# A change to a kernel

A Trainium2 kernel in Tile for eight cores. Each change is traced through the code before it is run; then its result is given, and at the end why.

## The inputs

From the reference program:

~~~python
D_MODEL = 2048
BATCH = 1
SEQ = 256
DEPTH = 1
CHUNK = 64
Q_BLOCK = 128
MIX_WIDTH = D_MODEL
MLA_HEADS = 8
MLA_Q_RANK = 512
MLA_KV_RANK = 256
MLA_NOPE_DIM = 128
MLA_ROPE_DIM = 64
MLA_V_DIM = 128
FOX_HEADS = 8
FOX_HEAD_DIM = 128
D_FF = 5632
MACARON_WEIGHT = 0.5
ROPE_THETA = 10000.0
EPS = 1e-6
N_MOD = 9
FOX_WIDTH = FOX_HEADS * FOX_HEAD_DIM
IN_SIZES = (MLA_Q_RANK, MLA_KV_RANK, MLA_ROPE_DIM, FOX_WIDTH, FOX_WIDTH, FOX_WIDTH, FOX_HEADS)
IN_WIDTH = sum(IN_SIZES)
IN_OFFSETS = tuple(int(v) for v in np.cumsum(IN_SIZES)[:-1])
kernel_name = "hybrid_mla_fox_macaron_adaln_block"
_drawn_inputs = setup_float32
def setup_float32(seed: int = 0) -> dict:
    key = jax.random.key(0)
    ks = jax.random.split(key, 32)
    f32 = jnp.float32
    L, D = DEPTH, D_MODEL
    def w(k, shape, fan_in, mult=1.0):
        return jax.random.normal(k, shape, f32) * (mult * fan_in ** -0.5)
    def gain(k, dim):
        return 1.0 + 0.05 * jax.random.normal(k, (L, dim), f32)
    return {
        "x": jax.random.normal(ks[0], (BATCH, SEQ, D), f32),
        "c": jax.random.normal(ks[1], (BATCH, D), f32),
        "w_ada": w(ks[2], (L, D, N_MOD * D), D, 0.5),
        "b_ada": 0.02 * jax.random.normal(ks[3], (L, N_MOD * D), f32),
        "g_ffn1_pre": gain(ks[4], D),
        "g_ffn1_post": gain(ks[5], D),
        "w1_gate": w(ks[6], (L, D, D_FF), D),
        "w1_up": w(ks[7], (L, D, D_FF), D),
        "w1_down": w(ks[8], (L, D_FF, D), D_FF),
        "g_mix_pre": gain(ks[9], D),
        "g_mix_post": gain(ks[10], D),
        "w_in": w(ks[11], (L, D, IN_WIDTH), D),
        "b_forget": jax.random.uniform(ks[12], (L, FOX_HEADS), f32, 1.0, 4.0),
        "g_q_a": gain(ks[13], MLA_Q_RANK),
        "w_uq": w(ks[14], (L, MLA_Q_RANK, MLA_HEADS * (MLA_NOPE_DIM + MLA_ROPE_DIM)), MLA_Q_RANK),
        "g_kv_a": gain(ks[15], MLA_KV_RANK),
        "w_ukv": w(ks[16], (L, MLA_KV_RANK, MLA_HEADS * (MLA_NOPE_DIM + MLA_V_DIM)), MLA_KV_RANK),
        "w_o": w(ks[17], (L, MIX_WIDTH, D), MIX_WIDTH),
        "g_ffn2_pre": gain(ks[18], D),
        "g_ffn2_post": gain(ks[19], D),
        "w2_gate": w(ks[20], (L, D, D_FF), D),
        "w2_up": w(ks[21], (L, D, D_FF), D),
        "w2_down": w(ks[22], (L, D_FF, D), D_FF),
    }
def setup_float32(seed=0):
    import zlib
    import numpy as np
    out = dict(_drawn_inputs(seed))
    spreads = {}
    factors = {'g_ffn1_pre': 5.306,
     'g_ffn1_post': 6.992,
     'g_mix_pre': 3.447,
     'g_mix_post': 3.882,
     'g_q_a': 8.0,
     'g_kv_a': 6.447,
     'g_ffn2_pre': 5.647,
     'g_ffn2_post': 8.0}
    for name, (base, spread) in spreads.items():
        noise = np.random.default_rng([zlib.crc32(name.encode()), seed]).standard_normal(out[name].shape)
        drawn = base * np.exp(spread * noise) if base else spread * noise
        out[name] = __import__('jax').numpy.asarray(drawn.astype(out[name].dtype))
    for name, factor in factors.items():
        out[name] = (out[name] * factor).astype(out[name].dtype)
    return out
def setup_inputs():
    return {k: jnp.asarray(v).astype(jnp.bfloat16) for k, v in setup_float32(0).items()}
~~~

## The kernel

This version passes the check below. Parts that the changes do not touch are left out, as marked.

~~~python
import math
import numpy as np
import ml_dtypes
import concourse.bass as bass
from concourse import mybir
F32 = mybir.dt.float32
BF = mybir.dt.bfloat16
FH = mybir.dt.float16
AF = mybir.ActivationFunctionType
OP = mybir.AluOpType
AX = mybir.AxisListType
P = 128
D = 2048
# ... lines 14 to 20 stand in the diff
    spec = {}
    for n in ("w1_gate", "w1_up", "w2_gate", "w2_up"):
        spec[n] = (None, None, a)
    for n in ("w1_down", "w2_down"):
        spec[n] = (None, a, None)
    return spec
def _consts():
    i = np.arange(P)
    ident = np.eye(P)
    chunk = np.where((i[None, :] // 64) <= (i[:, None] // 64), 0.0, NEG)
    causal = np.where(i[None, :] <= i[:, None], 0.0, NEG)
    cb = np.concatenate([ident, chunk, causal], axis=1).astype(ml_dtypes.bfloat16)
    s = -math.sqrt(128.0)
    tri = np.where(i[:, None] <= i[None, :], s, 0.0)
    u = np.concatenate([tri, np.full((P, P), s)], axis=1)
    half = 32
    inv = (np.float32(10000.0) ** (-np.arange(half, dtype=np.float32) / np.float32(half))).astype(np.float32)
    ang = np.arange(256, dtype=np.float32)[:, None] * inv[None, :]
    cos, sin = np.cos(ang).T, np.sin(ang).T
    c64 = np.concatenate([cos, cos], 0)
    s64 = np.concatenate([-sin, sin], 0)
# ... lines 42 to 47 stand in the diff
    G = [list(range(8))]
    cbn, cfn = _consts()
    cb_d = nc.inline_tensor(cbn, name="cb")
    cf_d = nc.inline_tensor(cfn, name="cf")
    import contextlib
    with contextlib.ExitStack() as st:
        sb = st.enter_context(tc.sbuf_pool(name="sb", bufs=1))
        wk = st.enter_context(tc.sbuf_pool(name="wk", bufs=2))
        wad = st.enter_context(tc.sbuf_pool(name="wad", bufs=6))
        w1p = st.enter_context(tc.sbuf_pool(name="w1p", bufs=1))
        pg = st.enter_context(tc.psum_pool(name="pg", bufs=3))
        py = st.enter_context(tc.psum_pool(name="py", bufs=2))
        ps = st.enter_context(tc.psum_pool(name="ps", bufs=3))
        def T(shape, dt, name):
            return sb.tile(shape, dt, name=name, tag=name)
        def W(shape, dt, name):
            return wk.tile(shape, dt, name=name, tag=name)
        def V(shape, dt, name):
            return w1p.tile(shape, dt, name=name, tag=name)
# ... lines 67 to 74 left out
            nc.scalar.activation(e[0:n, :], g, AF.Exp, scale=-1.0)
            nc.scalar.activation(e[0:n, :], e[0:n, :], AF.Ln, bias=1.0)
            nc.scalar.activation(e[0:n, :], e[0:n, :], AF.Exp, scale=-1.0)
            nc.vector.tensor_mul(e[0:n, :], e[0:n, :], g)
            nc.vector.tensor_mul(o, e[0:n, :], u)
# ... lines 80 to 92 stand in the diff
        def gather(dst, src, pattern):
            s = next(semi)
            i = cc.remote_dma_broadcast_einops(dst, src, remote_sem=s, repeat=pattern)
            cc.wait_inc(s, i, acquire=[dst])
        heavy = []
# ... lines 98 to 110 stand in the diff
        ident = cb[:, 0:P]
        identh_t = T([P, P], FH, "identh")
        nc.vector.tensor_copy(out=identh_t[:], in_=ident)
        identh = identh_t[:]
        chunkm = cb[:, P:2 * P]
        causalm = cb[:, 2 * P:3 * P]
        onesb_t = T([P, P], BF, "onesb")
        nc.vector.memset(onesb_t[:], 1.0)
        onesb = onesb_t[:]
        o256 = T([P, P], BF, "o256")
        nc.vector.memset(o256[:], 1.0 / 256)
        o512 = T([P, P], BF, "o512")
        nc.vector.memset(o512[:], 1.0 / 512)
        onesf_t = T([P, P], F32, "onesf")
        nc.vector.memset(onesf_t[:], 1.0)
        onesf = onesf_t[:]
# ... lines 127 to 132 stand in the diff
        for a in range(2):
            load(x_tok[a][:], ins["x"][0, a * P:(a + 1) * P, :])
        pid = nc.sync.partition_id()
        pidv = nc.vector.partition_id()
        for n, name in enumerate(names):
            nc.gpsimd.dma_start(out=par[16 + n * 16:32 + n * 16, :], in_=ins[name][0, :].rearrange("(k p) -> k p", p=P))
        def load_ada(j):
            tt = []
            for h in range(2):
                t = wad.tile([P, 8, 256], BF, name="wada", tag="wada")
                tt.append(t)
                for e in range(2):
                    r0 = h * 1024 + e * 512
                    src = ins["w_ada"][0, r0:r0 + 512, bass.ds(pid * 256 + j * D, 256)]
                    load(t[:, e * 4:(e + 1) * 4, :], src.rearrange("(k p) c -> p k c", p=P))
            return tt
        wa = {0: load_ada(0), 1: load_ada(1)}
        nc.sync.dma_start(out=bown[:].rearrange("j c p -> j (c p)"), in_=bv[:, bass.ds(pid * 256, 256)])
        wA = T([P, KD, 768], BF, "wA")
        wB = T([P, KD, 640], BF, "wB")
        wd = T([P, 6, D], BF, "wd")
        nc.gpsimd.memset(wd[64:128, 2, :], 0.0)
        hT = [T([P, 6, P], FH, f"hT{a}") for a in range(2)]
        for a in range(2):
            nc.gpsimd.memset(hT[a][64:128, 2, :], 0.0)
        def load_gu(pre, nm, c0, n, t, off, kp):
            src = ins[f"{pre}_{nm}"][0, :, c0:c0 + n].rearrange("(k p) c -> p k c", p=P)
            for k in range(0, KD, kp):
                load(t[:, k:k + kp, off:off + n], src[:, k:k + kp, :])
        def load_d(pre, g):
            c = slice(g * 512, (g + 1) * 512)
            src = ins[f"{pre}_down"]
            load(wd[:, 0:2, c], src[0, 0:256, c].rearrange("(f p) c -> p f c", p=P))
# ... lines 166 to 185 stand in the diff
        ce = T([P, 16], F32, "ce")
        nc.scalar.activation(ce[:], pT_ps[:, 0:16], AF.Exp, scale=-1.0)
        nc.vector.tensor_scalar(out=ce[:], in0=ce[:], scalar1=1.0, scalar2=None, op0=OP.add)
        nc.vector.reciprocal(out=ce[:], in_=ce[:])
        nc.vector.tensor_mul(cond[:], ce[:], pT_ps[:, 0:16])
        pT2 = ps.tile([P, 112], BF, name="pT2", tag="ps")
        nc.tensor.transpose(pT2[:, :], par[:, :], ident[0:112, 0:112])
# ... lines 193 to 195 left out
        def load_bias():
            bT = ps.tile([P, 2, 10], BF, name="bT", tag="ps")
            for c in range(2):
                nc.tensor.transpose(bT[:, c, 0:9], bown[:, c, :], ident[0:9, 0:9])
            nc.vector.tensor_copy(out=badaT[:].rearrange("p j c -> p c j"), in_=bT[:, :, 0:9])
        rope2 = cf[:, :]
        modown = {}
        def modvec(j):
            i = [i for i, v in enumerate(vsets) if j in v][0]
            if i not in modown:
                modown[i] = W([P, 2 * len(vsets[i])], F32, f"modown{i}")
            n = vsets[i].index(j)
            pm = ps.tile([P, 2], F32, name="pm", tag="ps")
            for c in range(2):
                for k in range(KD):
                    nc.tensor.matmul(pm[:, c:c + 1], lhsT=wa[j][k // 8][:, k % 8, c * P:(c + 1) * P],
                                     rhs=cond[:, k:k + 1], start=(k == 0), stop=(k == KD - 1))
# ... lines 213 to 215 left out
        def modsend(i):
            gather(modall[i][:], modown[i][:], "R p f -> S p R f")
        def mods(i):
            for j in vsets[i]:
                modvec(j)
            modsend(i)
        def mvec(j):
            for i, vs in enumerate(vsets):
                if j in vs:
                    n = vs.index(j)
                    return modall[i][:, :, 2 * n:2 * n + 2]
        def gain(i):
            return gains[:, i, :].rearrange("p (r c) -> p r c", c=2)
        def make_B(j_sc, gi, name):
            t = T([P, 8, 2], F32, name)
            nc.vector.scalar_tensor_tensor(out=t[:], in0=mvec(j_sc), scalar=1.0, in1=gain(gi), op0=OP.add, op1=OP.mult)
            return t[:].rearrange("p r c -> p (r c)")
        def make_A(j, gi, wgt, name):
            t = T([P, 8, 2], F32, name)
            nc.vector.scalar_tensor_tensor(out=t[:], in0=mvec(j), scalar=float(wgt), in1=gain(gi), op0=OP.mult, op1=OP.mult)
            return t[:].rearrange("p r c -> p (r c)")
        def make_S(j, name):
            t = T([P, 8, 2], F32, name)
            nc.vector.tensor_copy(out=t[:], in_=mvec(j))
            return t[:].rearrange("p r c -> p (r c)")
        xnT = [T([P, KD, P], FH, f"xnT{a}") for a in range(2)]
        h1 = xnT
        dgs = []
        for a in range(2):
            ss = W([P, 1], F32, "ss")
            junk = xnT[a][:].rearrange("p k t -> p (k t)").bitcast(BF)
            nc.scalar.activation(junk, x_tok[a][:], AF.Square, accum_out=ss[:])
            rs = W([P, 1], F32, "rs")
            rsqrt(rs[:], ss[:], 1.0 / D)
            dg = W([P, P], FH, "dg")
            nc.vector.tensor_scalar(out=dg[:], in0=ident, scalar1=rs[:], scalar2=None, op0=OP.mult)
            dgs.append(dg)
# ... lines 253 to 269 left out
        def own_xx():
            for a in range(2):
                sq = w1p.tile([P, 1, KD, 16], BF, name="xsq", tag="s3")
                nc.scalar.activation(sq[:, 0, :, :], xT[a][:], AF.Square)
                pst = colsums(sq[:], 1)
                nc.vector.tensor_copy(out=xx[a][:], in_=pst[:, 0, :])
        def warm(n):
            t = py.tile([P, 4, P], F32, name="warm", tag="yp")
            for _ in range(n):
                nc.tensor.matmul(t[:].rearrange("p a b -> p (a b)"), lhsT=ident, rhs=x_tok[0][:, 0:512], start=True, stop=True)
# ... lines 280 to 299 left out
        def gate_up(f, hk, a):
            t = pg.tile([P, 2, P], F32, name="gu", tag="gu")
            gu_mm(f, hk, t, 0)
            gu_mm(f, hk, t, 1)
            gu_act(f, a, t)
        def gate_up_split(f, hk, a):
            t = pg.tile([P, 2, P], F32, name="gu", tag="gu")
# ... lines 307 to 311 left out
        def gate_up2(hkf):
            tt = [pg.tile([P, 4, P], F32, name="gu2", tag="gu") for _ in range(2)]
            for a in range(2):
                for f in range(2):
                    gu_mm(f, hkf(a), tt[f][:, 2 * a:2 * a + 2, :], 0)
            for f in range(2):
                for a in range(2):
                    gu_mm(f, hkf(a), tt[f][:, 2 * a:2 * a + 2, :], 1)
                for a in range(2):
                    gu_act(f, a, tt[f][:, 2 * a:2 * a + 2, :])
        def gu_mm(f, hk, t, w):
            def mm(u, lf):
                for k in range(KD):
                    nc.tensor.matmul(t[:, u, :], lhsT=lf(k), rhs=hk(k), start=(k == 0), stop=(k == KD - 1))
            if f < 2:
                if w == 0:
                    mm(0, lambda k: wA[:, k, f * P:(f + 1) * P])
                else:
                    mm(1, lambda k: wB[:, k, f * P:(f + 1) * P])
            elif f == 2:
                if w == 0:
                    mm(0, lambda k: wA[:, k, 256:384])
            elif w == 0:
                mm(1, lambda k: wA[:, k, f * P:(f + 1) * P])
            else:
                mm(0, lambda k: wB[:, k, (f - 1) * P:f * P])
# ... lines 338 to 342 left out
        def proj_out(i, a, terms, fill=None, evac=None, step=2):
            ysend = wk.tile([P, 8, KD, 16], FH, name="ysend", tag="big4")
            for g in range(4):
                t = py.tile([P, 4, P], F32, name="yp", tag="yp")
                for jj in range(4):
                    dk = g * 4 + jj
                    for n, (lf, rhs) in enumerate(terms):
                        nc.tensor.matmul(t[:, jj, :], lhsT=lf(dk), rhs=rhs, start=(n == 0), stop=(n == len(terms) - 1))
                src = t[:].rearrange("p k (s t) -> p k s t", s=8)
                dst = ysend[:, :, g * 4:(g + 1) * 4, :].rearrange("p s k t -> p k s t")
                (evac or (nc.scalar.copy if g % 2 == 0 else nc.vector.tensor_copy))(out=dst, in_=src)
                if g % step == step - 1:
                    k0, k1 = (g + 1 - step) * 4, (g + 1) * 4
                    s = next(semi)
                    o = yrecv[i][a][:, :, k0 * 16:k1 * 16]
                    inc = cc.remote_dma_broadcast_einops(o, ysend[:, :, k0:k1, :].rearrange("p s k t -> p s (k t)"),
                                                         remote_sem=s, rearrange="R p S f -> S p R f")
                    cc.wait_inc(s, inc, acquire=[o])
                if fill:
                    fill(g)
            return yrecv[i][a]
        def go(g, n=1):
            for _ in range(n):
                next(g, None)
        def reduce_dve(yr):
            y = w1p.tile([P, KD, 16], F32, name="ysum", tag="xb")
            nc.vector.tensor_reduce(out=y[:].rearrange("p k t -> p (k t)"), in_=yr[:].rearrange("p r f -> p f r"),
                                    axis=AX.X, op=OP.add)
            return y
        def reduce(yr):
            yp = ps.tile([P, KD, 16], F32, name="ysum", tag="ps")
# ... lines 374 to 378 left out
        def bk(v):
            return v.unsqueeze(2).to_broadcast([P, KD, 16])
        def bt(v):
            return v.unsqueeze(1).to_broadcast([P, KD, 16])
        def colsums(sq, n):
            pst = ps.tile([P, n, 16], F32, name="pst", tag="ps")
            for k in range(KD):
                nc.tensor.matmul(pst[:], lhsT=onesb, rhs=sq[:, :, k, :], start=(k == 0), stop=(k == KD - 1))
            return pst
        def exchange(yr, a, A, B, S, i, after=None, dve=False):
            x, x2 = xT[a], xx[a]
            y = reduce_dve(yr) if dve else reduce(yr)
            s3 = V([P, 3, KD, 16], BF, "s3")
            t = V([P, KD, 16], F32, "yA")
            nc.scalar.activation(s3[:, 0, :, :], y[:], AF.Square)
            nc.vector.tensor_mul(t[:], y[:], bk(A))
            nc.scalar.activation(s3[:, 2, :, :], t[:], AF.Square)
            nc.vector.tensor_mul(s3[:, 1, :, :], x[:], t[:])
# ... lines 397 to 402 stand in the diff
            r = W([P, 16], F32, "r")
            rsqrt(r[:], pst[:, 0, :], 1.0 / D)
            u = W([P, 16], F32, "u")
            nc.vector.tensor_mul(u[:], pst[:, 2, :], r[:])
            nc.vector.scalar_tensor_tensor(out=u[:], in0=pst[:, 1, :], scalar=2.0, in1=u[:], op0=OP.mult, op1=OP.add)
            nc.vector.tensor_mul(u[:], u[:], r[:])
            nc.vector.tensor_add(x2[:], u[:], x2[:])
            r2 = W([P, 16], F32, "r2")
            rsqrt(r2[:], x2[:], 1.0 / D)
            nc.vector.tensor_mul(tb[:], tb[:], bt(r[:]))
            nc.vector.tensor_add(xb[:], xb[:], tb[:])
            nc.vector.tensor_mul(xb[:], xb[:], bt(r2[:]))
            ho = W([P, KD, 16], FH, "ho")
            last = nc.vector.tensor_add(ho[:], xb[:], bk(S() if callable(S) else S))
            gather(hall[i][a][:], ho[:].rearrange("p k t -> p (k t)"), "R p f -> S p R f")
            with tc.issue_after(last.ins):
                nc.vector.tensor_mul(t[:], t[:], bt(r[:]))
                nc.vector.tensor_add(x[:], x[:], t[:])
            if after:
                after(last.ins)
            yield
        def hk_of(i, a):
            v = hall[i][a][:].rearrange("p r (k t) -> p r k t", t=16)
            return lambda k: v[:, :, k, :]
# ... lines 427 to 510 stand in the diff
        def softmax_p(S, n, scale):
            w = n * P
            mx = W([P, 1], F32, "mx")
            nc.vector.reduce_max(out=mx[:], in_=S[:, 0:w], axis=AX.X)
            nm = W([P, 1], F32, "nm")
            nc.vector.tensor_scalar(out=nm[:], in0=mx[:], scalar1=-scale, scalar2=None, op0=OP.mult)
            pr = V([P, 256], F32, "pr")
            sm = W([P, 1], F32, "sm")
            nc.scalar.activation(pr[:, 0:w], S[:, 0:w], AF.Exp, bias=nm[:], scale=scale, accum_out=sm[:])
            rc = W([P, 1], F32, "rc")
            nc.vector.reciprocal(out=rc[:], in_=sm[:])
            pb = W([P, 256], FH, "pb")
            nc.vector.tensor_scalar(out=pb[:, 0:w], in0=pr[:, 0:w], scalar1=rc[:], scalar2=None, op0=OP.mult)
            return pb
        def attend(pb, n, vs):
            pt = ps.tile([P, 2, P], FH, name="pt", tag="ps")
            for b in range(n):
                nc.tensor.transpose(pt[:, b, :], pb[:, b * P:(b + 1) * P], identh)
            pT = V([P, 2, P], FH, "pT")
            nc.vector.tensor_copy(out=pT[:, 0:n, :], in_=pt[:, 0:n, :])
            po = ps.tile([P, P], F32, name="po", tag="ps")
            for b in range(n):
                nc.tensor.matmul(po[:], lhsT=vs[b], rhs=pT[:, b, :], start=(b == 0), stop=(b == n - 1))
            oT = W([P, P], FH, "oT")
            nc.scalar.copy(out=oT[:], in_=po[:])
            return oT
        def mixer_half(a):
            hk = hk_of(0, a)
            def projT(c0, n):
                t = pg.tile([P, 2, P], F32, name="gu", tag="gu")
                for k in range(KD):
                    nc.tensor.matmul(t[0:n, 0, :], lhsT=wi[:, k, c0:c0 + n], rhs=hk(k), start=(k == 0), stop=(k == KD - 1))
                return t
# ... lines 544 to 557 stand in the diff
            nc.vector.tensor_copy(out=vT[:], in_=t[:, 0, :])
            tv = ps.tile([P, P], FH, name="tv", tag="ps")
            nc.tensor.transpose(tv[:], vT[:], identh)
            v = T([P, P], FH, f"vf{a}")
            nc.vector.tensor_copy(out=v[:], in_=tv[:])
            vf.append(v)
            yield
            az = V([P, P], F32, "az")
            nc.scalar.activation(az[f96, :], z[f96, :], AF.Abs)
            nc.scalar.activation(az[f96, :], az[f96, :], AF.Exp, scale=-1.0)
            nc.scalar.activation(az[f96, :], az[f96, :], AF.Ln, bias=1.0)
            nc.vector.scalar_tensor_tensor(out=z[f96, :], in0=z[f96, :], scalar=0.0, in1=az[f96, :], op0=OP.min, op1=OP.subtract)
            nc.vector.tensor_scalar(out=z[f96, :], in0=z[f96, :], scalar1=-math.sqrt(128.0), scalar2=None, op0=OP.mult)
            ncum = T([P, P], F32, f"ncum{a}")
            nc.vector.tensor_tensor_scan(out=ncum[f96, :], data0=onesf[f96, :], data1=z[f96, :],
                                         initial=0.0 if a == 0 else nrow[0][f96, P - 1:P], op0=OP.mult, op1=OP.add)
            nrow.append(ncum)
            t = projT(128, 128)
            qf = V([P, P], FH, "qf")
            nc.scalar.copy(out=qf[:], in_=t[:, 0, :])
            yield
            t = projT(256, 128)
            kf = T([P, P], FH, f"kf{a}")
            nc.vector.tensor_copy(out=kf[:], in_=t[:, 0, :])
            kfT.append(kf)
            S = ps.tile([P, 256], F32, name="S", tag="ps")
            for b in range(a + 1):
                o = S[:, b * P:(b + 1) * P]
                nc.tensor.matmul(o, lhsT=qf[:], rhs=kfT[b][:], start=True, stop=False)
                if b == a:
                    nc.tensor.matmul(o, lhsT=ident, rhs=causalm, start=False, stop=False)
# ... lines 589 to 614 stand in the diff
            nc.vector.tensor_mul(rr[:], rope2[:, a * P:(a + 1) * P], r[:, P:2 * P])
            k_ = T([P, P], FH, f"kn{a}")
            nc.vector.tensor_mul(k_[:], t[:, 0, :], r[:, 0:P])
            kn.append(k_)
            v_ = T([P, P], FH, f"vm{a}")
            nc.scalar.activation(v_[:], t[:, 1, :], AF.Copy, scale=r[:, 2 * P:2 * P + 1])
            vm.append(v_)
            qm = V([P, P], FH, "qm")
            nc.vector.tensor_mul(qm[:], tq[:, 0, :], r[:, P:2 * P])
            rt = V([P, P], F32, "rt")
# ... lines 625 to 638 stand in the diff
            yield
            S = ps.tile([P, 256], F32, name="S", tag="ps")
            for b in range(a + 1):
                o = S[:, b * P:(b + 1) * P]
                nc.tensor.matmul(o, lhsT=qm[:], rhs=kn[b][:], start=True, stop=False)
                if b == a:
                    nc.tensor.matmul(o, lhsT=ident, rhs=chunkm, start=False, stop=False)
                nc.tensor.matmul(o, lhsT=qr[:], rhs=kr[b][:], start=False, stop=True)
            pbM = softmax_p(S, a + 1, SCM)
            yield
            oM = attend(pbM, a + 1, [t[:] for t in vm])
            yield
            yr2[a] = proj_out(1, a, [((lambda dk: wo[:, 0, dk * P:(dk + 1) * P]), oM[:]),
                                     ((lambda dk: wo[:, 1, dk * P:(dk + 1) * P]), oF[:])])
# ... lines 653 to 687 stand in the diff
            sq = V([P, 3, KD, 16], BF, "s3")
            yA = V([P, KD, 16], F32, "yA")
            if parts == 2:
                ys = reduce_dve(yr)
                nc.scalar.activation(sq[:, 0, :, :], ys[:], AF.Square)
                nc.vector.tensor_mul(yA[:], ys[:], bk(A3))
            else:
                ys = ps.tile([P, KD, 16], F32, name="ysum", tag="ps")
            pst = ps.tile([P, 16], F32, name="pst", tag="ps")
            for h in range(parts):
                c = slice(h * kp, (h + 1) * kp)
                if parts > 2:
                    for r in range(8):
                        nc.tensor.matmul(ys[:, c, :].rearrange("p k t -> p (k t)"), lhsT=identh,
                                         rhs=yr[:, r, h * kp * 16:(h + 1) * kp * 16], start=(r == 0), stop=(r == 7))
                    nc.scalar.activation(sq[:, 0, c, :], ys[:, c, :], AF.Square)
                    nc.vector.tensor_mul(yA[:, c, :], ys[:, c, :], A3[:, c].unsqueeze(2).to_broadcast([P, kp, 16]))
            for k in range(KD):
                nc.tensor.matmul(pst[:], lhsT=onesb, rhs=sq[:, 0, k, :], start=(k == 0), stop=(k == KD - 1))
            r = W([P, 16], F32, "r")
            rsqrt(r[:], pst[:], 1.0 / D)
            yield
            xf = W([P, KD, 16], BF, "xf")
            ob = sb.tile([16, KD, P], BF, name="ob", tag="xo")
            for g in range(2):
                c = slice(g * 8, (g + 1) * 8)
                nc.vector.tensor_mul(yA[:, c, :], yA[:, c, :], r[:].unsqueeze(1).to_broadcast([P, 8, 16]))
                nc.vector.tensor_add(xf[:, c, :], yA[:, c, :], xT[a][:, c, :])
                tp = ps.tile([16, 8, P], BF, name="tpf", tag="ps")
                for kk in range(8):
                    nc.tensor.transpose(tp[:, kk, :], xf[:, g * 8 + kk, :], ident)
                if g == 0:
                    nc.scalar.copy(out=ob[:, c, :], in_=tp[:])
                else:
                    nc.vector.tensor_copy(out=ob[:, c, :], in_=tp[:])
                cols = slice(g * 1024, (g + 1) * 1024)
                gather(fin[:, a, cols], ob[:, c, :].rearrange("t k p -> t (k p)"), "R t f -> S (R t) f")
                nc.sync.dma_start(out=out[0, a * P:(a + 1) * P, cols], in_=fin[:, a, cols])
            yield
        gate_up(4, hk_of(1, 0), 0)
# ... lines 728 to 734 stand in the diff
        fA = final(yr, 0, 2)
        gate_up(3, hk_of(1, 1), 1)
        go(fA)
        gate_up(4, hk_of(1, 1), 1)
        go(fA)
        gate_up(5, hk_of(1, 1), 1)
        fB = final(down(2, 1, step=1), 1, 4)
        go(fB, 2)
~~~

## The check

Each version is built for the chip and then run in the instruction-level simulator with its race detector on. The run must end, and the outputs must be finite and agree with the reference within bounds. A version can fail by a data race, a semaphore race, a deadlock, NaN or inf, wrong values, a read of memory that it has not written, or a refusal by the build. The simulator fills memory that was never written with NaN and refuses most reads of bytes that still belong to an earlier tile. Tile gives a tile its slot at its first write; tiles of one tag take their slots in the order in which the code first writes them, while other ready work may be reordered; a deadlock over slots is found when the kernel is built. The race detector takes semaphore waits and drains, with what follows from them, as order. Queue order serves between TensorE's matmuls and transposes, except in the row-tile case below; on another engine it does not order a compute instruction's write after an earlier compute instruction's read, whatever the distance. It also counts as data races, when nothing orders them, two engines on one PSUM bank and 32-partition quadrant, reads included; two matmuls from different row tiles of one tiling mode into one bank and quadrant; and two Pool instructions in which different Q7 cores both read or both write the same 16 partitions, the cores being counted from each operand's start partition. A wait on an engine's compute instruction covers its earlier compute instructions. Most reads of SBUF or PSUM bytes last written under another tensor's name are refused, padding included.

## Change 1, to the kernel above

~~~diff
--- before.py
+++ after.py
@@ -14,7 +14,7 @@
 KD = 16
 NF = 6
 EPS = 1e-6
-WINDOW = 4
+AHEAD = 2.35
 NEG = -1e30
 def input_shard_spec():
     a = ("core_a", "core_b", "hbm")
@@ -42,6 +42,12 @@
     t2 = np.concatenate([c64, s64], 0)
     cf = t2.astype(np.float32)
     return cb, cf
+def _sel():
+    e = np.zeros((104, P))
+    for i in range(64):
+        e[40 + i, i] = 1.0
+        e[40 + (i + 32) % 64, 64 + i] = 1.0
+    return e.astype(np.float16)
 def kernel(tc, ins, outs):
     nc = tc.nc
     out = outs[0]
@@ -80,13 +86,12 @@
         st.enter_context(tc.manual_schedule(engines={mybir.EngineType.PE, mybir.EngineType.SP}))
         yrecv = [[T([P, 8, 256], FH, f"yrecv{i}{a}") for a in range(2)] for i in range(2)]
         hall = [[T([P, 8, 256], FH, f"hall{i}{a}") for a in range(2)] for i in range(2)]
-        vsets = [[0, 1], [2, 4], [3], [5, 7, 6], [8]]
+        vsets = [[0, 1], [2, 4], [3], [5], [7, 6], [8]]
         modall = [T([P, 8, len(v) * 2], F32, f"modall{i}") for i, v in enumerate(vsets)]
-        qall = [T([P, 4, 128], FH, f"qall{a}") for a in range(2)]
-        kvall = [T([P, 2, 128], FH, f"kvall{a}") for a in range(2)]
-        peall = [T([64, 128], FH, f"peall{a}") for a in range(2)]
-        shared = [t[:] for l in (*yrecv, *hall) for t in l] + [t[:] for t in (*modall[:4], *qall, *kvall, *peall)]
-        nsem = 4 + 8 + 4 + 2
+        latall = [T([104, 8, P], FH, f"latall{a}") for a in range(2)]
+        wf = T([P, 8, 16], BF, "wf")
+        shared = [t[:] for l in (*yrecv, *hall) for t in l] + [t[:] for t in (*modall[:5], *latall, wf)]
+        nsem = 5 + 8 + 4 + 2 + 1
         ccst = st.enter_context(contextlib.ExitStack())
         cc = ccst.enter_context(tc.collective(replica_groups=G, shared_outs=shared, sems=nsem))
         semi = iter(cc.sems)
@@ -98,13 +103,19 @@
         gates = []
         def load(dst, src):
             i = nc.sync.dma_start(out=dst, in_=src)
-            if len(heavy) >= WINDOW:
-                tc.add_manual_dep(i.ins, heavy[-WINDOW].ins.name,
-                                  mybir.DependencyInfo(mybir.DependencyClass.Sync, mybir.DependencyReason.DATA), reason="window")
+            n = 2 * int(np.prod(dst.shape))
+            us = 0.06 + n * max(1.0, 512 / (2 * dst.shape[-1])) / 360e3
+            acc = 0.0
+            for j, t in reversed(heavy):
+                if acc >= AHEAD:
+                    tc.add_manual_dep(i.ins, j.ins.name,
+                                      mybir.DependencyInfo(mybir.DependencyClass.Sync, mybir.DependencyReason.DATA), reason="window")
+                    break
+                acc += t
             for gi in gates:
                 tc.add_manual_dep(i.ins, gi.name, mybir.DependencyInfo(mybir.DependencyClass.Sync, mybir.DependencyReason.DATA), reason="gate")
             gates.clear()
-            heavy.append(i)
+            heavy.append((i, us))
             return i
         cb = T([P, 3 * P], BF, "cb")
         nc.scalar.dma_start(out=cb[:], in_=cb_d[:, :])
@@ -127,6 +138,8 @@
         par = T([112, P], BF, "par")
         names = ["g_ffn1_pre", "g_ffn1_post", "g_mix_pre", "g_mix_post", "g_ffn2_pre", "g_ffn2_post"]
         nc.scalar.dma_start(out=par[0:16, :], in_=ins["c"][0, :].rearrange("(k p) -> k p", p=P))
+        glr = T([8, 104], BF, "glr")
+        nc.vector.memset(glr[:], 0.0)
         bown = T([9, 2, P], BF, "bown")
         bv = ins["b_ada"][0, :].rearrange("(j x) -> j x", j=9)
         x_tok = [wk.tile([P, D], BF, name="xtok", tag="big4") for a in range(2)]
@@ -166,20 +179,28 @@
             load(wd[0:64, 2, c], src[0, 256:320, c])
             load(wd[:, 3:5, c], src[0, 320:576, c].rearrange("(f p) c -> p f c", p=P))
             load(wd[:, 5, c], src[0, 576:704, c])
-        def load_ffn(pre, extra={}):
-            parts = [("gate", 0, 320, wA, 0, 4), ("up", 0, 256, wB, 0, 4), ("up", 256, 448, wA, 320, 2), ("gate", 320, 384, wB, 256, 2)]
-            for n, pt in enumerate(parts):
+        def load_ffn(pre, ada=()):
+            for pt in (("gate", 0, 320, wA, 0, 4), ("up", 0, 256, wB, 0, 4), ("up", 256, 448, wA, 320, 2), ("gate", 320, 384, wB, 256, 2)):
                 load_gu(pre, *pt)
-                if n in extra:
-                    extra[n]()
             for g in range(4):
                 load_d(pre, g)
+            for j in ada:
+                wa[j] = load_ada(j)
         xo = T([32, D], BF, "xo")
         for a in range(2):
             nc.sync.dma_start(out=xo[a * 16:(a + 1) * 16, :], in_=ins["x"][0, bass.ds(pid * 16 + a * P, 16), :])
+        wfo = T([P, 2, 8], BF, "wfo")
+        nc.sync.dma_start(out=wfo[:], in_=ins["w_in"][0, bass.ds(pid * 256, 256), 3904:3912].rearrange("(k p) c -> p k c", p=P))
+        bf_ = T([1, 2], BF, "bf_")
+        nc.sync.dma_start(out=bf_[0:1, 0:1], in_=ins["b_forget"][0:1, bass.ds(pid, 1)])
+        gq, gkv = ins["g_q_a"], ins["g_kv_a"]
+        nc.sync.dma_start(out=glr[0:4, :], in_=gq[0, 0:416].rearrange("(s p) -> s p", p=104))
+        nc.sync.dma_start(out=glr[4:5, 0:96], in_=gq[0:1, 416:512])
+        nc.sync.dma_start(out=glr[4:5, 96:104], in_=gkv[0:1, 0:8])
+        nc.sync.dma_start(out=glr[5:7, :], in_=gkv[0, 8:216].rearrange("(s p) -> s p", p=104))
+        nc.sync.dma_start(out=glr[7:8, 0:40], in_=gkv[0:1, 216:256])
         cf = T([P, 2 * P], F32, "cf")
         nc.sync.dma_start(out=cf[:], in_=cf_d[:, :])
-        load_ffn("w1")
         pT_ps = ps.tile([P, 112], BF, name="pT_ps", tag="ps")
         nc.tensor.transpose(pT_ps[:, 0:16], par[0:16, :], ident[0:16, 0:16])
         cond = T([P, 16], FH, "cond")
@@ -397,6 +418,7 @@
             yield
             pst = colsums(s3, 3)
             xb = V([P, KD, 16], F32, "xb")
+            B = B() if callable(B) else B
             nc.vector.tensor_mul(xb[:], x[:], bk(B))
             tb = V([P, KD, 16], F32, "tb")
             nc.vector.tensor_mul(tb[:], t[:], bk(B))
@@ -427,84 +449,99 @@
         def down(i, a, fill=None, evac=None, step=2):
             return proj_out(i, a, [((lambda dk, f=f: wd[:, f, dk * P:(dk + 1) * P]), hT[a][:, f, :]) for f in range(6)], fill, evac, step)
         wi = T([P, KD, 512], BF, "wi")
-        wf = T([P, KD, 8], BF, "wf")
         w_in = ins["w_in"]
-        def ld_in(c0, off, n):
+        QS = [(s, slice(0, 96 if s == 4 else 104)) for s in range(5)]
+        KVS = [(4, slice(96, 104)), (5, slice(0, 104)), (6, slice(0, 104)), (7, slice(0, 40))]
+        sel = T([104, P], FH, "sel")
+        sel_d = nc.inline_tensor(_sel(), name="seld")
+        nc.sync.dma_start(out=sel[:], in_=sel_d[:, :])
+        nc.gpsimd.memset(wi[:, :, 105:128], 0.0)
+        gl = T([104, 8], F32, "gl")
+        def ld_in(c0, off, n, kp):
             src = w_in[0, :, off].rearrange("(k p) c -> p k c", p=P)
-            kp = 4 if n == 128 else 8 if n == 64 else 16
             for k in range(0, KD, kp):
                 load(wi[:, k:k + kp, c0:c0 + n], src[:, k:k + kp, :])
-        def load_mixer():
-            nc.gpsimd.memset(wi[:, :, 105:128], 0.0)
-            ld_in(0, bass.ds(pid * 64, 64), 64)
-            ld_in(64, bass.ds(pid * 32 + 512, 32), 32)
-            ld_in(97, bass.ds(pid * 8 + 768, 8), 8)
-            nc.sync.dma_start(out=wf[:], in_=w_in[0, :, 3904:3912].rearrange("(k p) c -> p k c", p=P))
-            wraw = wad.tile([P, 8, 256], BF, name="wraw", tag="wada")
-            v = ins["w_uq"][0].rearrange("(p j) c -> p j c", j=4)
-            nc.sync.dma_start(out=wraw[:, 0:4, 0:192], in_=v[:, :, bass.ds(pid * 192, 192)])
-            nc.sync.dma_start(out=wraw[:, 0:4, 192:224], in_=v[:, :, bass.ds(pid * 192 + 160, 32)])
-            nc.sync.dma_start(out=wraw[:, 0:4, 224:256], in_=v[:, :, bass.ds(pid * 192 + 128, 32)])
-            v = ins["w_ukv"][0].rearrange("(p j) c -> p j c", j=2)
-            nc.sync.dma_start(out=wraw[:, 4:6, :], in_=v[:, :, bass.ds(pid * 256, 256)])
-            wuq = T([P, 4, 256], FH, "wuq")
-            wkv = T([P, 2, 256], FH, "wkv")
-            gq = T([P, 4], BF, "gq")
-            nc.sync.dma_start(out=gq[:], in_=ins["g_q_a"][0, :].rearrange("(p j) -> p j", j=4))
-            gkv = T([P, 2], BF, "gkv")
-            nc.sync.dma_start(out=gkv[:], in_=ins["g_kv_a"][0, :].rearrange("(p j) -> p j", j=2))
-            bf_ = T([P, 2], BF, "bf_")
-            nc.sync.dma_start(out=bf_[96:97, 0:1], in_=ins["b_forget"][0:1, bass.ds(pid, 1)])
-            for n in (2, 0, 1):
-                ld_in(128 + n * 128, bass.ds(pid * 128 + 832 + n * 1024, 128), 128)
-            wo = T([P, 2, D], BF, "wo")
-            def load_wo():
-              for n in range(2):
+        def load_lat():
+            ld_in(1, bass.ds(pid * 104, 104), 104, 8)
+        def load_fox(n):
+            ld_in(128 + n * 128, bass.ds(pid * 128 + 832 + n * 1024, 128), 128, 4)
+        wraw_t = []
+        def load_up():
+            wraw = wad.tile([P, 2048], BF, name="wraw", tag="wada")
+            wq = wraw[:, 0:960].rearrange("p (s c) -> p s c", c=192)
+            wk_ = wraw[:, 960:1984].rearrange("p (s c) -> p s c", c=256)
+            v = ins["w_uq"][0, :, bass.ds(pid * 192, 192)]
+            nc.sync.dma_start(out=wq[0:104, 0:4, :], in_=v[0:416].rearrange("(s p) c -> p s c", p=104))
+            nc.sync.dma_start(out=wq[0:96, 4, :], in_=v[416:512])
+            v = ins["w_ukv"][0, :, bass.ds(pid * 256, 256)]
+            nc.sync.dma_start(out=wk_[96:104, 0, :], in_=v[0:8])
+            nc.sync.dma_start(out=wk_[0:104, 1:3, :], in_=v[8:216].rearrange("(s p) c -> p s c", p=104))
+            nc.sync.dma_start(out=wk_[0:40, 3, :], in_=v[216:256])
+            wraw_t.extend([wq, wk_])
+        wo = T([P, 2, D], BF, "wo")
+        def load_wo():
+            for n in range(2):
                 for c in range(0, D, 1024):
                     load(wo[:, n, c:c + 1024], ins["w_o"][0, bass.ds(pid * 128 + n * 1024, 128), c:c + 1024])
-            gqf = T([P, 6], F32, "gqf")
-            bsel = T([P, 1], F32, "bsel")
-            def prep(after):
-                with tc.issue_after(after):
-                    nc.vector.tensor_copy(out=wi[:, :, 96:97], in_=wf[:, :, bass.ds(pidv, 1)])
-                    nc.vector.tensor_copy(out=bsel[96:97, :], in_=bf_[96:97, 0:1])
-                    nc.vector.tensor_copy(out=gqf[:, 0:4], in_=gq[:])
-                    nc.vector.tensor_copy(out=gqf[:, 4:6], in_=gkv[:])
-                    for j in range(4):
-                        nc.vector.tensor_scalar(out=wuq[:, j, :], in0=wraw[:, j, :], scalar1=gqf[:, j:j + 1], scalar2=None, op0=OP.mult)
-                    for j in range(2):
-                        nc.vector.tensor_scalar(out=wkv[:, j, :], in0=wraw[:, 4 + j, :], scalar1=gqf[:, 4 + j:5 + j], scalar2=None, op0=OP.mult)
-            return wuq, wkv, wo, bsel, prep, load_wo
+        wuqt = []
+        wkv = T([104, 4, 256], FH, "wkv")
+        bsel = T([1, 1], F32, "bsel")
+        def prep():
+            wq, wk_ = wraw_t
+            wuq = sb.tile([104, 5, 256], FH, name="wuq", tag="xnT0")
+            wuqt.append(wuq)
+            for s, rs in QS:
+                nc.vector.tensor_scalar(out=wuq[rs, s, 0:192], in0=wq[rs, s, :], scalar1=gl[rs, s:s + 1], scalar2=None, op0=OP.mult)
+            for rs, ss in ((slice(0, 104), slice(0, 4)), (slice(0, 96), slice(4, 5))):
+                nc.vector.tensor_copy(out=wuq[rs, ss, 192:224], in_=wuq[rs, ss, 160:192])
+                nc.vector.tensor_copy(out=wuq[rs, ss, 224:256], in_=wuq[rs, ss, 128:160])
+            for s, rs in KVS:
+                nc.vector.tensor_scalar(out=wkv[rs, s - 4, :], in0=wk_[rs, s - 4, :], scalar1=gl[rs, s:s + 1], scalar2=None, op0=OP.mult)
+        def prep_f():
+            gather(wf[:], wfo[:].rearrange("p k c -> p (k c)"), "R p f -> S p R f")
+            v = wf[:].rearrange("p r (k c) -> p (r k) c", c=8)
+            nc.vector.tensor_copy(out=wi[:, :, 0:1], in_=v[:, :, bass.ds(pidv, 1)])
+            nc.vector.tensor_copy(out=bsel[:], in_=bf_[0:1, 0:1])
+            tg = ps.tile([104, 8], BF, name="tg", tag="ps")
+            nc.tensor.transpose(tg[:], glr[:], ident[0:8, 0:8])
+            nc.vector.tensor_copy(out=gl[:], in_=tg[:])
         def h1k(a):
             return lambda k: h1[a][:, k, :]
-        gate_up2(h1k)
-        for j in (2, 4, 3):
-            wa[j] = load_ada(j)
-        wuq, wkv, wo, bsel, prep, load_wo = load_mixer()
-        gate_up(2, h1k(0), 0)
-        gate_up(2, h1k(1), 1)
-        for f in (3, 4, 5):
-            gate_up(f, h1k(0), 0)
+        load_ffn("w1", (2, 4))
+        load_up()
+        wa[3] = load_ada(3)
+        load_lat()
+        for n in (2, 0, 1):
+            load_fox(n)
+        wa[5] = load_ada(5)
+        load_wo()
+        wa[7] = load_ada(7)
+        wa[6] = load_ada(6)
+        load_ffn("w2")
+        wa[8] = load_ada(8)
+        H = [h1k(0), h1k(1)]
+        for a in range(2):
+            for f in range(2):
+                gate_up(f, H[a], a)
+        for f in range(2, 6):
+            gate_up(f, H[0], 0)
         own_xx()
-        gate_up(3, h1k(1), 1)
+        prep_f()
+        gate_up(2, H[1], 1)
         yrA = down(0, 0)
-        gate_up(4, h1k(1), 1)
+        prep()
+        gate_up(3, H[1], 1)
         modvec(2)
+        gate_up(4, H[1], 1)
         modvec(4)
         modsend(1)
-        gate_up(5, h1k(1), 1)
+        A1, B2 = make_A(2, 1, 0.5, "A1"), make_B(4, 2, "B2")
+        exA = exchange(yrA, 0, A1, B2, lambda: S2, 0)
+        gate_up(5, H[1], 1)
         modvec(3)
         modsend(2)
-        A1, B2, S2 = make_A(2, 1, 0.5, "A1"), make_B(4, 2, "B2"), make_S(3, "S2")
-        exA = exchange(yrA, 0, A1, B2, S2, 0, prep)
+        S2 = make_S(3, "S2")
         go(exA)
-        yrB = down(0, 1, lambda g: go(exA) if g == 0 else None, evac=nc.scalar.copy)
-        load_wo()
-        exB = exchange(yrB, 1, A1, B2, S2, 0)
-        for j in (5, 7, 6):
-            wa[j] = load_ada(j)
-        load_ffn("w2")
-        wa[8] = load_ada(8)
         kfT, vf, kn, kr, vm, lgf, nrow = [], [], [], [], [], [], []
         SCM = 1.0 / math.sqrt(192.0)
         SCF = 1.0 / math.sqrt(128.0)
@@ -544,14 +581,10 @@
             t = projT(0, 128)
             lat = V([105, P], FH, "lat")
             nc.vector.tensor_copy(out=lat[:], in_=t[0:105, 0, :])
-            f96 = slice(96, 97)
+            f96 = slice(0, 1)
             z = V([P, P], F32, "z")
             nc.vector.tensor_scalar(out=z[f96, :], in0=t[f96, 0, :], scalar1=bsel[f96, :], scalar2=None, op0=OP.add)
-            s = next(semi)
-            inc = cc.remote_dma_broadcast_einops(qall[a][:], lat[0:64, :], remote_sem=s, repeat="R (i j) f -> S (R i) j f", sizes={"j": 4})
-            inc += cc.remote_dma_broadcast_einops(kvall[a][:], lat[64:96, :], remote_sem=s, repeat="R (i j) f -> S (R i) j f", sizes={"j": 2})
-            inc += cc.remote_dma_broadcast_einops(peall[a][:], lat[97:105, :], remote_sem=s, repeat="R p f -> S (R p) f")
-            cc.wait_inc(s, inc, acquire=[qall[a][:], kvall[a][:], peall[a][:]])
+            gather(latall[a][:], lat[1:105, :], "R p f -> S p R f")
             yield
             t = projT(384, 128)
             vT = V([P, P], FH, "vT")
@@ -589,26 +622,28 @@
                 nc.tensor.matmul(o, lhsT=onesf[f96, :], rhs=nrow[b][f96, :], start=False, stop=True)
             pbF = softmax_p(S, a + 1, SCF)
             yield
-            sk = V([P, 2, P], BF, "lsq2")
-            nc.scalar.activation(sk[:], kvall[a][:], AF.Square)
-            sq = V([P, 4, P], BF, "lsq4")
-            nc.vector.tensor_mul(sq[:], qall[a][:], qall[a][:])
-            t = pg.tile([P, 2, P], F32, name="pkv", tag="gu")
+            L = latall[a]
+            wuq = wuqt[0]
+            sq = V([104, 8, P], BF, "lsq")
+            nc.scalar.activation(sq[:, 4:8, :], L[:, 4:8, :], AF.Square)
+            nc.vector.tensor_mul(sq[:, 0:4, :], L[:, 0:4, :], L[:, 0:4, :])
+            t = pg.tile([P, 3, P], F32, name="pkv", tag="gu")
             tq = pg.tile([P, 2, P], F32, name="pq", tag="gu")
             pst = ps.tile([P, 2 * P + 1], F32, name="plat", tag="ps")
-            for j in range(2):
-                nc.tensor.matmul(t[:, 0, :], lhsT=wkv[:, j, 0:P], rhs=kvall[a][:, j, :], start=(j == 0), stop=(j == 1))
-            for j in range(2):
-                nc.tensor.matmul(t[:, 1, :], lhsT=kvall[a][:, j, :], rhs=wkv[:, j, P:2 * P], start=(j == 0), stop=(j == 1))
-            for j in range(2):
-                nc.tensor.matmul(pst[:, 0:P], lhsT=o256[:], rhs=sk[:, j, :], start=(j == 0), stop=(j == 1))
-            for j in range(2):
-                nc.tensor.matmul(pst[:, 2 * P:2 * P + 1], lhsT=sk[:, j, :], rhs=o256[:, 0:1], start=(j == 0), stop=(j == 1))
-            for j in range(4):
-                nc.tensor.matmul(pst[:, P:2 * P], lhsT=o512[:], rhs=sq[:, j, :], start=(j == 0), stop=(j == 3))
+            nc.tensor.matmul(t[:, 2, :], lhsT=sel[:], rhs=L[:, 7, :], start=True, stop=True)
+            for s, rs in KVS:
+                nc.tensor.matmul(t[:, 0, :], lhsT=wkv[rs, s - 4, 0:P], rhs=L[rs, s, :], start=(s == 4), stop=(s == 7))
+            for s, rs in KVS:
+                nc.tensor.matmul(t[:, 1, :], lhsT=L[rs, s, :], rhs=wkv[rs, s - 4, P:2 * P], start=(s == 4), stop=(s == 7))
             for u in range(2):
-                for j in range(4):
-                    nc.tensor.matmul(tq[:, u, :], lhsT=wuq[:, j, u * P:(u + 1) * P], rhs=qall[a][:, j, :], start=(j == 0), stop=(j == 3))
+                for s, rs in QS:
+                    nc.tensor.matmul(tq[:, u, :], lhsT=wuq[rs, s, u * P:(u + 1) * P], rhs=L[rs, s, :], start=(s == 0), stop=(s == 4))
+            for s, rs in KVS:
+                nc.tensor.matmul(pst[:, 0:P], lhsT=o256[rs, :], rhs=sq[rs, s, :], start=(s == 4), stop=(s == 7))
+            for s, rs in KVS:
+                nc.tensor.matmul(pst[:, 2 * P:2 * P + 1], lhsT=sq[rs, s, :], rhs=o256[rs, 0:1], start=(s == 4), stop=(s == 7))
+            for s, rs in QS:
+                nc.tensor.matmul(pst[:, P:2 * P], lhsT=o512[rs, :], rhs=sq[rs, s, :], start=(s == 0), stop=(s == 4))
             r = V([P, 2 * P + 1], F32, "lr")
             rsqrt(r[:], pst[:], 1.0)
             rr = V([P, P], F32, "rr")
@@ -625,14 +660,10 @@
             nc.vector.tensor_mul(rt[:], tq[:, 1, :], rr[:])
             qr = V([64, P], FH, "qr")
             nc.vector.tensor_add(qr[:], rt[0:64, :], rt[64:128, :])
-            k1 = w1p.tile([64, P], F32, name="k1", tag="rr")
-            nc.vector.tensor_mul(k1[:], peall[a][:], rope2[0:64, a * P:(a + 1) * P])
-            k2 = w1p.tile([64, P], F32, name="k2", tag="az")
-            for h in range(2):
-                src = slice(32 - h * 32, 64 - h * 32)
-                nc.vector.tensor_mul(k2[h * 32:h * 32 + 32, :], peall[a][src, :], rope2[64 + h * 32:96 + h * 32, a * P:(a + 1) * P])
+            k1 = w1p.tile([P, P], F32, name="k1", tag="az")
+            nc.vector.tensor_mul(k1[:], t[:, 2, :], rope2[:, a * P:(a + 1) * P])
             kr_ = T([64, P], FH, f"kr{a}")
-            nc.vector.tensor_add(kr_[:], k1[:], k2[:])
+            nc.vector.tensor_add(kr_[:], k1[0:64, :], k1[64:128, :])
             kr.append(kr_)
             yield
             oF = attend(pbF, a + 1, [t[:] for t in vf])
@@ -653,35 +684,43 @@
             yield
         yr2 = [None, None]
         mA, mB = mixer_half(0), mixer_half(1)
-        go(mA, 5)
-        go(mA, 2)
+        def fillB(g):
+            if g == 0:
+                go(exA)
+            if g == 2:
+                go(mA)
+        yrB = down(0, 1, fillB, evac=nc.scalar.copy)
+        exB = exchange(yrB, 1, A1, B2, S2, 0)
+        go(mA, 3)
         go(exB)
         go(mA, 2)
         go(exB)
+        go(mA, 3)
         modvec(5)
+        modsend(3)
+        A2 = make_A(5, 3, 1.0, "A2")
+        ex2A = exchange(yr2[0], 0, A2, lambda: B3, lambda: S3, 1)
+        go(mB, 4)
+        go(ex2A)
         modvec(7)
         modvec(6)
-        modsend(3)
-        A2, B3, S3 = make_A(5, 3, 1.0, "A2"), make_B(7, 4, "B3"), make_S(6, "S3")
-        ex2A = exchange(yr2[0], 0, A2, B3, S3, 1)
+        modsend(4)
+        B3, S3 = make_B(7, 4, "B3"), make_S(6, "S3")
         go(ex2A)
+        go(mB, 2)
+        go(mB, 3)
         warm(2)
-        go(ex2A)
-        go(mB, 5)
-        warm(2)
+        ex2B = exchange(yr2[1], 1, A2, B3, S3, 1)
         gate_up(0, hk_of(1, 0), 0)
-        go(mB, 2)
         gate_up(1, hk_of(1, 0), 0)
-        go(mB, 2)
-        ex2B = exchange(yr2[1], 1, A2, B3, S3, 1, dve=True)
+        go(ex2B)
         gate_up(2, hk_of(1, 0), 0)
+        go(ex2B)
         gate_up(3, hk_of(1, 0), 0)
-        go(ex2B)
-        go(ex2B)
         ccst.close()
         yrecv.append([sb.tile([P, 8, 256], FH, name=f"yr2{a}", tag=f"yrecv0{a}") for a in range(2)])
         fin = sb.tile([P, 2, D], BF, name="fin", tag="wi")
-        cc = ccst.enter_context(tc.collective(replica_groups=G, shared_outs=[fin[:], modall[4][:]] + [t[:] for t in yrecv[2]], sems=11))
+        cc = ccst.enter_context(tc.collective(replica_groups=G, shared_outs=[fin[:], modall[5][:]] + [t[:] for t in yrecv[2]], sems=11))
         semi = iter(cc.sems)
         def final(yr, a, parts):
             kp = KD // parts
@@ -728,7 +767,7 @@
         gate_up(5, hk_of(1, 0), 0)
         gate_up(0, hk_of(1, 1), 1)
         yr = down(2, 0)
-        mods(4)
+        mods(5)
         A3 = make_A(8, 5, 0.5, "A3")
         gate_up(1, hk_of(1, 1), 1)
         gate_up(2, hk_of(1, 1), 1)
~~~

### Trace

1. The diff in order.
 - `AHEAD` replaces `WINDOW`; `load` picks its manual dependency by estimated microseconds.
 - `_sel()` and `sel` give a [104,128] selection matrix.
 - `vsets` has six sets; `latall` replaces `qall`, `kvall` and `peall`; `wf` becomes a gathered tile; `nsem` becomes 20.
 - `glr`, `wfo` and `bf_` have small SP loads.
 - `load_ffn` gains `ada`; its `w1` call moves down.
 - `B` may be callable in `exchange`.
 - The mixer loads split into `load_lat`, `load_fox`, `load_up`, `load_wo`, `prep` and `prep_f`; `wuq` takes tag `xnT0`; `wraw` keeps tag `wada`.
 - All loads, `load_ffn("w2")` included, now stand in front of the first `gate_up`.
 - The forget row moves from partition 96 to 0; the latent matmuls use row slices `QS` and `KVS`; rope goes through `t[:, 2, :]`.
 - The generators interleave differently; `modall[5]` and `mods(5)` end the kernel.

2. Semaphores. The first collective uses five `modsend` calls (0 to 4), four `proj_out` calls at two sends each (8), four `hall` gathers, two `latall` gathers and one `wf` gather: 5+8+4+2+1 = 20, the new `nsem`. The second uses modsend(5), two sends of `down(2, 0)`, four of `down(2, 1, step=1)` and four `fin` gathers: 11. Both agree.

3. Latent layout. Core r sends `lat[1:105, :]`, columns 104r to 104r+103 of 832. Slots 0 to 3 hold q 0..415; slot 4 rows 0:96 hold q 416..511 and rows 96:104 hold kv 0..7; slots 5 and 6 hold kv 8..215; slot 7 rows 0:40 hold kv 216..255 and rows 40:104 hold the 64 rope rows. `QS`, `KVS`, `glr`, `wq` and `wk_` follow the same cut. `sel` row 40+i feeds output i, and row 40+(i+32)%64 feeds 64+i, which matches `[cos; cos; -sin; sin]` in `rope2`. The values fit.

4. Are there row-tile conflicts in the `pkv` and `plat` banks? `t` is [128,3,128] fp32, 1536 bytes, one bank. Rows 96:104 use a 32-row tile at 96; rows 0:96 and 0:104 need the 128-row tile, and 0:40 a 64-row tile at 0. No two matmuls there are different row tiles of one mode. Each group finishes before the next `start=True`, and the Trainium skill's PSUM page says `first_mm` clears bits, not data. This closes.

5. Forget row. `wi[:, :, 0:1]` is written from `v[:, :, bass.ds(pidv, 1)]`, where (r k) indexes row block 2r+k, as `wfo` loaded it. `lat`, `z`, `bsel`, `ncum` and `onesf` all use row 0. `nrow[0][f96, P - 1:P]` is written in half 0. Closed.

6. `wuq` on tag `xnT0`. The slot is 4096 bytes, and `wuq` needs 5*256*2 = 2560. The old tile is read as `H[0]` by `gate_up` f = 0 to 5, all traced before `prep()`. So the first write of `wuq` waits for those six `gate_up` calls. In itself that is an order, with no conflict.

7. Which weights does the first `gate_up` read? `wA`, `wB` and `wd` are each one tile, made once (`wA = T([P, KD, 768], BF, "wA")`). The new code traces `load_ffn("w1", (2, 4))`, then the mixer loads, then `load_ffn("w2")`, and only then `for f in range(2): gate_up(f, H[a], a)`. Both calls write the same bytes: `("gate", 0, 320, wA, 0, 4)` fills `wA[:, :, 0:320]` from w1 and afterwards from w2. Tile takes dependencies from the access history in trace order, so the read `wA[:, k, f * P:(f + 1) * P]` of FFN 1 depends on the w2 write. The old code called `load_ffn("w2")` after `down(0, 1, ...)`, when all FFN 1 readers had been traced. FFN 1 would therefore compute with `w2` weights, if the program ran at all.

8. Can it run? The pool `wad` has six slots of tag `wada`, and SP and PE keep code order by `manual_schedule`. First writes on SP in order: wa[0] two tiles, wa[1] two, wa[2] two (six slots full), wa[4] two, `wraw` one, wa[3] two. The last tile of wa[3] is the eleventh, so five earlier tiles must be released before it is written. wa[0] and wa[1] give at most four; their readers partly lie in lines left out, which cannot help with the fifth.

9. The fifth release must come from wa[2], wa[4] or `wraw`.
 - wa[2] is read by `modvec(2)`, which on PE follows all of `gate_up(f, H[0], 0)` and `down(0, 0)`.
 - wa[4] is read by `modvec(4)`, later still.
 - `wraw` is read by `prep()`, whose `wuq` writes need the `xnT0` slot, so all `gate_up` calls on `H[0]` (step 6).
 Each therefore waits for the first `gate_up`.

10. What does the first `gate_up` wait for? By step 7, for the w2 load into `wA`. That DMA is on the SP queue behind wa[3], in code order: `load_up()`, `wa[3] = load_ada(3)`, `load_lat()`, the fox loads, `wa[5]`, `load_wo()`, `wa[7]`, `wa[6]`, `load_ffn("w2")`. So SP stands at the eleventh `wada` tile until PE passes the first `gate_up`, and PE stands at that `gate_up` until SP passes the eleventh tile. Could another engine break it? Every load named is `nc.sync.dma_start`, and PE may not take `modvec(2)` early because its order is fixed. The cycle stays shut, and wa[5], wa[7] and wa[6] would each repeat it.

11. Remaining places. `B3` and `S3` are lambdas resolved in later steps of `ex2A`: the first `go(ex2A)` stops before `B()`, and `B3, S3 = ...` stands before the second. `S2` is bound before `go(exA)`. The 104-partition remote source has no rule against it in the Trainium skill, which does not say more on remote shapes.

12. Weighing. Two faults share one cause, the w2 loads traced ahead of the FFN 1 readers. The wrong weights would show only in a finished run. The cycle between the `wada` slots on SP and `gate_up` on PE exists on every schedule that keeps both orders, and a slot deadlock is found at the build. The forecast is a deadlock.

Verdict before the run: it deadlocks (chance of passing: 4 in 100).

### Result

The version deadlocked.

~~~text
concourse.bass_interp.DeadlockException: Deadlock detected!
Tile xsq_893 (needed by I-894, InstActivation from kernel.py::294) is waiting for a slot of tag 's3' of pool 'w1p' (bufs=1); all of that tag's slots are held by xsq_873.
Tile wada_492 (needed by I-493, InstDMACopy from kernel.py::105) is waiting for a slot of tag 'wada' (without tag= or offset=, a tile's tag is its name) of pool 'wad' (bufs=6); all of that tag's slots are held by wada_471, wada_474, wada_477, wada_480, wada_489, wraw_483.
If the tiles on a line above must be live at the same time, raise bufs= for their tag or give some of them another tag.
Core 0, ins I-494, InstDMACopy from kernel.py::105 deadlocked waiting for instruction I-493, InstDMACopy from kernel.py::105 to start in instruction I-494
Core 0, ins I-495, InstDMACopy from kernel.py::105 deadlocked waiting for instruction I-494, InstDMACopy from kernel.py::105 to start in instruction I-495
Core 0, ins I-500, InstDMACopy from kernel.py::105 deadlocked waiting for instruction I-496, InstDMACopy from kernels/t
~~~

## Trying a fix

Steps 7 to 10 found this fault. Holders wada_471 to wada_480 are wa[2] and wa[4], wraw_483 is `wraw`, wada_489 and waiting wada_492 are wa[3]; xsq_893 waits because PE never reaches the `colsums` of xsq_873. The w2 loads must be traced behind `down(0, 1, ...)`.

~~~diff
--- before.py
+++ after.py
@@ -518,6 +518,4 @@
         wa[7] = load_ada(7)
         wa[6] = load_ada(6)
-        load_ffn("w2")
-        wa[8] = load_ada(8)
         H = [h1k(0), h1k(1)]
         for a in range(2):
@@ -692,4 +690,6 @@
         yrB = down(0, 1, fillB, evac=nc.scalar.copy)
         exB = exchange(yrB, 1, A1, B2, S2, 0)
+        load_ffn("w2")
+        wa[8] = load_ada(8)
         go(mA, 3)
         go(exB)
~~~

FFN 1 then reads w1 weights, and up to `modvec(2)` it waits only for loads in front of wa[3]. PE reaches `modvec(2)`, which frees slots for wada_492; the last tile of wa[6] needs nothing later than `modvec(3)`, and wa[8] needs `modvec(5)`. The SP order stays as it was, and no tile or semaphore is added. The risk is a hidden fault in the 104-row latent layout or the new interleaving, neither of which has run yet. Chance of passing: 72 in 100.

The patched version passed the check.

The pass shows that, for the check, no fault is left in the patched version; it was not run on a chip. The patch cures the fault. It keeps the hoisted mixer and `load_ada` loads and the SP load order, so it gives up no printed part of the change but the early trace position. Moving `wa[8] = load_ada(8)` along was not tested alone and is not proven necessary.

## Why change 1 failed

The rule comes from Tile's access history: a read depends on the last write traced before it, whatever load the author meant. On a queue held to code order, a load behind a blocked slot cannot start. Before the change only the w1 loads of `wA`, `wB` and `wd` were traced ahead of the FFN 1 readers; `load_ffn("w2")` followed `down(0, 1, ...)`, the last reader of `wd` there.

On a chip. The build stops while the instructions are being ordered, so no program exists and nothing reaches a chip.

The trace in hindsight. The forecast was right, and steps 7 to 10 decided it.

Step 8 rested partly on left-out lines for the readers of wa[0] and wa[1]; the message settles that those four tiles were freed, since none is among the holders. The second fault named in step 7, FFN 1 reading w2 weights, has the same cause. It was never reached in a run, and the patched version does not have it, because there the w2 loads are traced after `down(0, 1, ...)`. The pass also settles, for the check, the row tiles of step 4 and the lambdas of step 11.

To carry over. When loads into a reused weight tile are hoisted, check that every reader of the old contents is still traced before them. Then count the slots of any tag that the same in-order queue must fill first, and find which engine frees them.
